# MLP second matmul: the last chunk's plain and seven-product units interleaved, with the norm hand-off and start-up engine choices adjusted

A Trainium2 kernel in Tile, reviewed for correctness before it was run.

## The reference

~~~python
import jax, jax.numpy as jnp
from jax import lax
import numpy as np
D_MODEL = 2048
BATCH = 1
SEQ = 256
DEPTH = 2
CHUNK = 64
N_MIXERS = 2
N_HEADS = 16
HEAD_DIM = D_MODEL // N_HEADS
Q_BLOCK = 128
SGU_CHUNK = 128
SGU_WIDTH = D_MODEL
SGU_GROUPS = 16
SGU_GROUP_DIM = SGU_WIDTH // SGU_GROUPS
D_FF = 4 * D_MODEL
N_FOX = (DEPTH + 1) // 2
N_SGU = DEPTH // 2
EPS = 1e-6
NEG_INF = -1e30
kernel_name = "fox_gmlp_interleaved_hybrid"
def rmsnorm(x, g):
    xf = x.astype(jnp.float32)
    y = xf * lax.rsqrt(jnp.mean(xf * xf, axis=-1, keepdims=True) + EPS)
    return (y * g.astype(jnp.float32)).astype(x.dtype)
def forgetting_attention(h, w_in, b_f, g_q, g_k, w_out):
    B, S, _ = h.shape
    proj = h @ w_in
    q, k, v, f_logit = jnp.split(proj, [D_MODEL, 2 * D_MODEL, 3 * D_MODEL], axis=-1)
    q = q.reshape(B, S, N_HEADS, HEAD_DIM)
    k = k.reshape(B, S, N_HEADS, HEAD_DIM)
    v = v.reshape(B, S, N_HEADS, HEAD_DIM)
    q = rmsnorm(q, g_q).astype(jnp.float32) * (HEAD_DIM ** -0.5)
    k = rmsnorm(k, g_k).astype(jnp.float32)
    log_f = jax.nn.log_sigmoid((f_logit + b_f).astype(jnp.float32))
    c = jnp.cumsum(log_f, axis=1).transpose(0, 2, 1)
    outs = []
    for i in range(S // Q_BLOCK):
        q0 = i * Q_BLOCK
        kend = q0 + Q_BLOCK
        qb = q[:, q0:kend]
        kb = k[:, :kend]
        vb = v[:, :kend]
        s = jnp.einsum('bqhd,bkhd->bhqk', qb, kb)
        s = s + (c[:, :, q0:kend, None] - c[:, :, None, :kend])
        q_pos = q0 + jnp.arange(Q_BLOCK)
        k_pos = jnp.arange(kend)
        mask = k_pos[None, :] <= q_pos[:, None]
        s = jnp.where(mask[None, None], s, NEG_INF)
        p = jax.nn.softmax(s, axis=-1)
        outs.append(jnp.einsum('bhqk,bkhd->bqhd', p.astype(vb.dtype), vb))
    o = jnp.concatenate(outs, axis=1).reshape(B, S, D_MODEL)
    return o @ w_out
def spatial_gating(h, w_in, b_in, g_v, w_s, b_s, w_out):
    B, S, _ = h.shape
    uv = jax.nn.gelu(h @ w_in + b_in)
    u, v = jnp.split(uv, 2, axis=-1)
    n_chunks = S // SGU_CHUNK
    v = v.reshape(B, n_chunks, SGU_CHUNK, SGU_GROUPS, SGU_GROUP_DIM)
    v = rmsnorm(v, g_v)
    tril = jnp.tril(jnp.ones((SGU_CHUNK, SGU_CHUNK), dtype=bool))
    w_causal = jnp.where(tril[None], w_s, jnp.zeros_like(w_s))
    mixed = jnp.einsum('gts,bnsgd->bntgd', w_causal, v)
    mixed = mixed + b_s.T[None, None, :, :, None]
    gated = u * mixed.reshape(B, S, SGU_WIDTH)
    return gated @ w_out
def squared_relu_mlp(h, w1, w2):
    a = jax.nn.relu(h @ w1)
    return (a * a) @ w2
def setup_inputs(seed: int = 0) -> dict:
    key = jax.random.key(seed)
    ks = jax.random.split(key, 20)
    f32 = jnp.float32
    d_in = D_MODEL ** -0.5
    x = jax.random.normal(ks[0], (BATCH, SEQ, D_MODEL), f32)
    g_mix = 1.0 + 0.05 * jax.random.normal(ks[1], (DEPTH, D_MODEL), f32)
    g_mlp = 1.0 + 0.05 * jax.random.normal(ks[2], (DEPTH, D_MODEL), f32)
    fox_w_in = d_in * jax.random.normal(ks[3], (N_FOX, D_MODEL, 3 * D_MODEL + N_HEADS), f32)
    fox_b_f = jnp.linspace(2.0, 6.0, N_HEADS, dtype=f32)[None, :] + 0.1 * jax.random.normal(ks[4], (N_FOX, N_HEADS), f32)
    fox_g_q = 1.0 + 0.05 * jax.random.normal(ks[5], (N_FOX, HEAD_DIM), f32)
    fox_g_k = 1.0 + 0.05 * jax.random.normal(ks[6], (N_FOX, HEAD_DIM), f32)
    fox_w_out = d_in * jax.random.normal(ks[7], (N_FOX, D_MODEL, D_MODEL), f32)
    sgu_w_in = d_in * jax.random.normal(ks[8], (N_SGU, D_MODEL, 2 * SGU_WIDTH), f32)
    sgu_b_in = 0.02 * jax.random.normal(ks[9], (N_SGU, 2 * SGU_WIDTH), f32)
    sgu_g_v = 1.0 + 0.05 * jax.random.normal(ks[10], (N_SGU, SGU_GROUPS, SGU_GROUP_DIM), f32)
    sgu_w_s = 0.5 * SGU_CHUNK ** -0.5 * jax.random.normal(ks[11], (N_SGU, SGU_GROUPS, SGU_CHUNK, SGU_CHUNK), f32)
    sgu_b_s = 1.0 + 0.1 * jax.random.normal(ks[12], (N_SGU, SGU_GROUPS, SGU_CHUNK), f32)
    sgu_w_out = SGU_WIDTH ** -0.5 * jax.random.normal(ks[13], (N_SGU, SGU_WIDTH, D_MODEL), f32)
    mlp_w1 = d_in * jax.random.normal(ks[14], (DEPTH, D_MODEL, D_FF), f32)
    mlp_w2 = 0.5 * D_FF ** -0.5 * jax.random.normal(ks[15], (DEPTH, D_FF, D_MODEL), f32)
    return {"x": x, "g_mix": g_mix, "g_mlp": g_mlp,
            "fox_w_in": fox_w_in, "fox_b_f": fox_b_f, "fox_g_q": fox_g_q, "fox_g_k": fox_g_k, "fox_w_out": fox_w_out,
            "sgu_w_in": sgu_w_in, "sgu_b_in": sgu_b_in, "sgu_g_v": sgu_g_v, "sgu_w_s": sgu_w_s, "sgu_b_s": sgu_b_s, "sgu_w_out": sgu_w_out,
            "mlp_w1": mlp_w1, "mlp_w2": mlp_w2}
def reference(x, g_mix, g_mlp, fox_w_in, fox_b_f, fox_g_q, fox_g_k, fox_w_out,
              sgu_w_in, sgu_b_in, sgu_g_v, sgu_w_s, sgu_b_s, sgu_w_out, mlp_w1, mlp_w2):
    for i in range(DEPTH):
        h = rmsnorm(x, g_mix[i])
        j = i // N_MIXERS
        if i % N_MIXERS == 0:
            x = x + forgetting_attention(h, fox_w_in[j], fox_b_f[j], fox_g_q[j], fox_g_k[j], fox_w_out[j])
        else:
            x = x + spatial_gating(h, sgu_w_in[j], sgu_b_in[j], sgu_g_v[j], sgu_w_s[j], sgu_b_s[j], sgu_w_out[j])
        h = rmsnorm(x, g_mlp[i])
        x = x + squared_relu_mlp(h, mlp_w1[i], mlp_w2[i])
    return x
_drawn_inputs = setup_inputs
def setup_inputs(seed=0):
    import zlib
    import numpy as np
    out = dict(_drawn_inputs(seed))
    spreads = {}
    factors = {'fox_g_q': 3.941, 'fox_g_k': 4.481, 'sgu_b_in': 5.017, 'sgu_g_v': 6.966}
    for name, (base, spread) in spreads.items():
        noise = np.random.default_rng([zlib.crc32(name.encode()), seed]).standard_normal(out[name].shape)
        drawn = base * np.exp(spread * noise) if base else spread * noise
        out[name] = __import__('jax').numpy.asarray(drawn.astype(out[name].dtype))
    for name, factor in factors.items():
        out[name] = (out[name] * factor).astype(out[name].dtype)
    return out
~~~

## The kernel before

This version passed the check below.

Parts that the change does not touch are left out, as marked.

~~~python
from contextlib import ExitStack
import concourse.bass as bass
import concourse.tile as tile
from concourse import mybir
from concourse.masks import make_identity
F32 = mybir.dt.float32
F32R = mybir.dt.float32r
AF = mybir.ActivationFunctionType
ALU = mybir.AluOpType
AX = mybir.AxisListType
P = 128
D = 2048
S = 256
NT = S // P
KB = D // P
HEADS = 16
HD = D // HEADS
DFF = 4 * D
NSL = 512
GH = 4
EPS = 1e-6
NEG_INF = -1e30
C_GMIX0, C_GMLP0, C_GMIX1, C_GMLP1 = 0, 16, 32, 48
C_GQ, C_GK, C_GV, C_BU, C_BF = 64, 65, 66, 82, 98
N_PAR = 114
HALF = 1024
STAGE_BUFS = 4
SPLIT_BUFS = 4
SPLIT_AHEAD = 3
LOAD_AHEAD = SPLIT_AHEAD + STAGE_BUFS - 1
MC = 8
UNITS = (2, 2, 2, 2, 2, 2, 2, 0)
class Build:
    def __init__(self, tc, ins, out):
        self.tc, self.nc, self.ins, self.out = tc, tc.nc, ins, out
        self.halves = []
        self.steps = []
        self.sums = {}
        self.quads = {}
        self.tasks = {}
        self.split = {}
        self.staged = {}
    def load(self, i):
        if i >= len(self.halves) or i in self.staged or callable(self.halves[i]):
            return
        st = self.p_stage.tile([P, HALF], F32, name="w_stage")
        self.staged[i] = st
# ... lines 48 to 50 left out
    def sum_up(self, i):
        for fn in self.sums.get(i, ()):
            fn()
    def split_hi(self, i):
        if i >= len(self.halves):
            return
        if callable(self.halves[i]):
            self.staged[i] = self.halves[i]()
        hi = self.p_split.tile([P, HALF], F32R, name="w_hi", bufs=SPLIT_BUFS + 1)
        self.split[i] = [hi, None]
        for sl in self.pieces(i):
            self.nc.scalar.copy(out=hi[:, sl], in_=self.staged[i][:, sl])
    def split_lo(self, i):
        if i >= len(self.halves):
            return
        st, hi = self.staged[i], self.split[i][0]
        lo = self.split[i][1] = self.p_split.tile([P, HALF], F32R, name="w_lo")
        for sl in self.pieces(i):
            self.nc.vector.tensor_tensor(out=lo[:, sl], in0=st[:, sl], in1=hi[:, sl].bitcast(F32), op=ALU.subtract)
    def pieces(self, i):
        n = 2 if i < 2 else 1
        w = HALF // n
        return [slice(j * w, (j + 1) * w) for j in range(n)]
    def at(self, step, fn):
        self.tasks.setdefault(step, []).append(fn)
    def unit_x(self, chunks, opnd, done, by_token=False):
        nc = self.nc
        acc = []
        for c, src in enumerate(chunks):
            for h in range(2):
                i = len(self.halves)
                self.halves.append(src[:, h * HALF:(h + 1) * HALF])
                def work(i=i, k0=c * 4 + h * 2):
                    if not acc:
                        acc.extend(self.acc() for _ in range(NT))
                    hi, lo = self.split[i]
                    o = getattr(self, opnd)
                    order = [(k, t) for k in range(2) for t in range(NT)]
                    if by_token and k0 == KB - 2:
                        order.sort(key=lambda kt: kt[1])
                    for k, t in order:
                        kb = k0 + k
                        ws = slice(k * NSL, (k + 1) * NSL)
                        xh = o[:, kb, 0, t * P:(t + 1) * P]
                        xl = o[:, kb, 1, t * P:(t + 1) * P]
                        nc.tensor.matmul(out=acc[t], lhsT=xh, rhs=hi[:, ws], start=(kb == 0), stop=False)
                        nc.tensor.matmul(out=acc[t], lhsT=xh, rhs=lo[:, ws], start=False, stop=False)
                        nc.tensor.matmul(out=acc[t], lhsT=xl, rhs=hi[:, ws], start=False, stop=(kb == KB - 1))
                self.steps.append(work)
        last = len(self.steps) - 1
        self.at(last, lambda: done(acc, last))
        return last
    def mm_w(self, i, acc, kb, opnd):
        nc = self.nc
# ... lines 105 to 107 left out
        nc.tensor.matmul(out=acc, lhsT=hi[:, ws], rhs=o[:, kb, :, :].rearrange("p a s -> p (a s)"),
                         start=(kb == 0), stop=False)
        nc.tensor.matmul(out=acc[:, 0:S], lhsT=lo[:, ws], rhs=o[:, kb, 0, :], start=False, stop=(kb == KB - 1))
    def chunk_w(self, src, opnd, done):
        i = len(self.halves)
        self.halves += [src[:, 0:HALF], src[:, HALF:]]
        acc = []
        for h in range(2):
            def work(h=h):
                if not acc:
                    acc.append(self.acc())
                for kb in range(8 * h, 8 * h + 8):
                    self.mm_w(i + h, acc[0], kb, opnd)
            self.steps.append(work)
        last = len(self.steps) - 1
        self.at(last, lambda: done(acc[0], last))
        return last
    def acc(self):
        return self.p_acc.tile([P, NSL], F32, name="acc")
    def aux(self):
        return self.p_aux.tile([P, NSL], F32, name="aux")
    def rsqrt(self, ss, n, inv, name):
        nc = self.nc
        v = self.small.tile([P, n], F32, name=name + "_v")
        r = self.small.tile([P, n], F32, name=name)
        nc.vector.tensor_scalar(out=v, in0=ss, scalar1=inv, scalar2=EPS, op0=ALU.mult, op1=ALU.add)
        nc.gpsimd.tensor_tensor(out=r, in0=v, in1=self.mhalf[:, 0:n], op=ALU.pow)
        return r
    def square_sum(self, ss, t, n):
        junk = self.tmp.tile([P, 2, S], F32, name="m_a").rearrange("p a s -> p (a s)")
        self.nc.scalar.activation(out=junk, in_=self.x[:, t, n * NSL:(n + 1) * NSL], func=AF.Square,
                                  accum_out=ss[:, t, n:n + 1])
    def total_rsqrt(self, ss, key):
        tot = self.small.tile([P, NT], F32, name="tot_" + key)
        self.nc.vector.tensor_reduce(out=tot, in_=ss, axis=AX.X, op=ALU.add)
        self.r[key] = self.rsqrt(tot, NT, 1.0 / D, "r_" + key)
    def h_init(self, i):
        for k in (2 * i, 2 * i + 1):
            self.put_scaled(self.xT[:, k * S:(k + 1) * S], C_GMIX0, k)
    def put_scaled(self, src, gcol, kb):
        nc = self.nc
        g = self.par[:, gcol + kb:gcol + kb + 1]
        hi, lo = self.H[:, kb, 0, :], self.H[:, kb, 1, :]
        nc.scalar.activation(out=hi, in_=src, func=AF.Copy, scale=g)
        nc.vector.scalar_tensor_tensor(out=lo, in0=src, scalar=g, in1=hi.bitcast(F32), op0=ALU.mult, op1=ALU.subtract)
    def put_parts(self, src, hi, lo):
        nc = self.nc
        nc.scalar.copy(out=hi, in_=src)
        nc.vector.tensor_tensor(out=lo, in0=src, in1=hi.bitcast(F32), op=ALU.subtract)
    def residual(self, n, acc, scale, out=False):
        nc = self.nc
        for t in range(NT):
            w = NSL // 2 if out and n == 3 else NSL
            for a in range(0, NSL, w):
                c0 = n * NSL + a
                xs, part = self.x[:, t, c0:c0 + w], acc[t][:, a:a + w]
                if scale is None:
                    nc.vector.tensor_tensor(out=xs, in0=part, in1=xs, op=ALU.add)
                else:
                    nc.vector.scalar_tensor_tensor(out=xs, in0=part, scalar=scale[:, t:t + 1], in1=xs,
                                                   op0=ALU.mult, op1=ALU.add)
                if out:
                    nc.sync.dma_start(out=self.out[t * P:(t + 1) * P, c0:c0 + w], in_=xs)
    def next_norm(self, n, step, gcol, key):
        nc = self.nc
        if n == 0:
            self.ss[key] = self.small.tile([P, NT, 4], F32, name="ss_" + key)
# ... lines 175 to 217 left out
    def alloc_a(self):
        self.A = self.p_a.tile([P, KB, 2, S], F32R, name="A")
    def x_norm(self):
        nc = self.nc
        ss = self.small.tile([P, NT, 4], F32, name="ss_mix0")
# ... lines 223 to 230 left out
    def fox_f(self):
        nc = self.nc
        wf = self.att.tile([P, GH, S + P], F32, name="scores").rearrange("p h s -> p (h s)")
        wf = wf[:, 0:KB * HEADS].rearrange("p (k h) -> p k h", h=HEADS)
        nc.sync.dma_start(out=wf, in_=self.ins["fox_f"].rearrange("p (k h) -> p k h", h=HEADS))
        f = self.att.tile([P, KB, 2, HEADS], F32R, name="f_parts")
        sel = self.small.tile([2 * HEADS, HEADS], F32, name="sel")
        z = self.att.tile([P, GH, S + P], F32, name="probsT").rearrange("p h s -> p (h s)")[0:2 * HEADS, 0:2 * S]
# ... lines 239 to 258 left out
    def fox_f_gate(self):
        nc = self.nc
        n = NT * HEADS
        T = lambda name: self.small.tile([P, n], F32, name=name)
# ... lines 263 to 278 left out
    def fox_c(self):
# ... lines 280 to 286 left out
        self.c = self.small.tile([P, NT * HEADS], F32, name="c_tok")
# ... lines 288 to 291 left out
        nct = self.att.tile([P, GH, P], F32, name="tt0").rearrange("p h s -> p (h s)")[0:HEADS, 0:S]
        nc.vector.tensor_scalar(out=nct, in0=pt[0:HEADS, 0:S], scalar1=-1.0, scalar2=None, op0=ALU.mult)
        nc.gpsimd.dma_start(out=self.c_dram, in_=nct)
    def fox_bias(self, g):
        nc = self.nc
        self.cb = self.att.tile([P, GH, S], F32, name="cb")
        rows = self.c_dram[g * GH:(g + 1) * GH, :].rearrange("h s -> (h s)").unsqueeze(0)
        nc.gpsimd.dma_start(out=self.cb.rearrange("p h s -> p (h s)"), in_=rows.broadcast_to([P, GH * S]))
    def fox_mask(self):
        nc, cb = self.nc, self.cb
        t0 = self.t0 = self.att.tile([P, GH, P], F32, name="tt0")
# ... lines 303 to 305 left out
    def fox_qk(self, g, w, acc, step):
# ... lines 307 to 309 left out
        q = self.att.tile([P, NT * GH, HD], F32, name="qk_nat")
        sq = self.att.tile([P, NT * GH, HD], F32, name="qk_sq")
# ... lines 312 to 315 left out
        ss = self.small.tile([P, NT * GH], F32, name="ss_qk")
        nc.vector.tensor_reduce(out=ss, in_=sq, axis=AX.X, op=ALU.add)
        r = self.rsqrt(ss, NT * GH, 1.0 / HD, "r_qk")
        qT = self.att.tile([P, GH, S], F32, name=nm + "T")
# ... lines 320 to 322 left out
        def transposes():
            for hp in range(2):
# ... lines 325 to 332 left out
                else:
                    nc.vector.tensor_scalar(out=o, in0=ps, scalar1=self.par[:, C_GK:C_GK + 1], scalar2=None,
                                            op0=ALU.mult)
        self.at(step + 1, norm)
        self.at(step + 3, transposes)
        if w == 0:
            self.at(step + (5 if g == 0 else 4), lambda: self.fox_bias(g))
    def fox_v(self, g, acc, step):
        r0 = self.r["mix0"]
        self.v = self.att.tile([P, NT, GH * HD], F32, name="v_nat")
        for t in range(NT):
            self.nc.scalar.activation(out=self.v[:, t, :], in_=acc[t], func=AF.Copy, scale=r0[:, t:t + 1])
    def fox_scores(self, g, hp):
        nc = self.nc
        if hp == 0:
            self.s = self.att.tile([P, GH, S + P], F32, name="scores")
# ... lines 349 to 363 left out
    def fox_softmax(self, g):
        nc, s = self.nc, self.s
        parts = (slice(0, P), slice(P, P + S))
        nmax = self.small.tile([P, 2, GH], F32, name="nmax")
        den = self.small.tile([P, 2, GH], F32, name="den")
        rden = self.small.tile([P, 2, GH], F32, name="rden")
# ... lines 370 to 381 left out
    def fox_pT(self, g, hp):
        nc = self.nc
        if hp == 0:
            self.pT = self.att.tile([P, GH, S + P], F32, name="probsT")
# ... lines 386 to 391 left out
    def fox_av(self, g, hp):
        nc = self.nc
        ps = self.aux()
        for j in range(2):
            h = 2 * hp + j
            nc.tensor.matmul(out=ps[:, j * S:(j + 1) * S], lhsT=self.v[:, 0, h * HD:(h + 1) * HD],
                             rhs=self.pT[:, h, 0:S], start=True, stop=False)
            nc.tensor.matmul(out=ps[:, j * S + P:(j + 1) * S], lhsT=self.v[:, 1, h * HD:(h + 1) * HD],
                             rhs=self.pT[:, h, S:S + P], start=False, stop=True)
        kb = g * GH + 2 * hp
        src = ps.rearrange("p (h s) -> p h s", s=S)
        self.put_parts(src, self.A[:, kb:kb + 2, 0, :], self.A[:, kb:kb + 2, 1, :])
    def out_proj(self, name, gcol, key):
        for n in range(4):
            def done(acc, step, n=n):
                self.residual(n, acc, None)
                tr = self.next_norm(n, step, gcol, key)
                self.at(step + (2 if n < 3 else 1), tr)
            self.unit_x([self.ins[name][n * 4 + c] for c in range(4)], "A", done)
    def pair_w3(self, srcs, done, late=False):
        nc = self.nc
        i = len(self.halves)
        acc = []
        index = {}
        def run(parts, new):
            for c, h in new:
                index[c, h] = len(self.halves)
                self.halves.append(srcs[c][:, h * HALF:(h + 1) * HALF])
            def work():
                if not acc:
                    if late:
                        acc.extend(self.acc()[:, 0:S] for _ in range(2))
                    else:
                        bank = self.acc()
                        acc.extend((bank[:, 0:S], bank[:, S:2 * S], bank))
                for c, a, b in parts:
                    for kb in range(a, b):
                        hi, lo = self.split[index[c, kb // 8]]
                        ws = slice((kb % 8) * P, (kb % 8 + 1) * P)
                        xh, xl = self.H[:, kb, 0, :], self.H[:, kb, 1, :]
                        nc.tensor.matmul(out=acc[c], lhsT=hi[:, ws], rhs=xh, start=(kb == 0), stop=False)
                        nc.tensor.matmul(out=acc[c], lhsT=hi[:, ws], rhs=xl, start=False, stop=False)
                        nc.tensor.matmul(out=acc[c], lhsT=lo[:, ws], rhs=xh, start=False, stop=(kb == KB - 1))
            self.steps.append(work)
        if late:
            run([(0, 0, 8)], [(0, 0)])
            yield
            run([(0, 8, 12), (1, 0, 4)], [(0, 1)])
            yield
            run([(1, 4, 12)], [(1, 0)])
            yield
            run([(0, 12, 16), (1, 12, 16)], [(1, 1)])
        else:
            for c in range(2):
                for h in range(2):
                    run([(c, 8 * h, 8 * h + 8)], [(c, h)])
                    if (c, h) != (1, 1):
                        yield
        self.at(len(self.steps) - 1, lambda: done(acc))
        yield
    def relu2(self, c, p):
        nc = self.nc
        rb2 = self.rb.unsqueeze(1).broadcast_to([P, 2, S])
        def done(acc):
            a = self.tmp.tile([P, 2, S], F32, name="m_a")
            if len(acc) == 3:
                nc.vector.scalar_tensor_tensor(out=a, in0=acc[2].rearrange("p (b s) -> p b s", s=S), scalar=0.0, in1=rb2,
                                               op0=ALU.max, op1=ALU.mult)
            else:
                for j in range(2):
                    nc.vector.scalar_tensor_tensor(out=a[:, j, :], in0=acc[j], scalar=0.0, in1=self.rb,
                                                   op0=ALU.max, op1=ALU.mult)
            nc.scalar.activation(out=a, in_=a, func=AF.Square)
            o = self.A[:, 8 * (c % 2):8 * (c % 2) + 8, :, :].rearrange("p (q k) a s -> p q k a s", q=2)[:, :, p, :, :]
            nc.scalar.copy(out=o[:, :, 0, :], in_=a)
            self.at(self.now + 1, lambda: self.quarters(c, p, a, o))
        return done
    def quarters(self, c, p, a, o):
        nc = self.nc
        nc.vector.tensor_tensor(out=o[:, :, 1, :], in0=a, in1=o[:, :, 0, :].bitcast(F32), op=ALU.subtract)
        if not (self.by_sums(c, 0) or self.by_sums(c, 1)):
            return
        s = self.sp.tile([P, 4, P], F32, name="sums")
        a11, a21, a12, a22 = a[:, 0, 0:P], a[:, 0, P:S], a[:, 1, 0:P], a[:, 1, P:S]
        nc.vector.tensor_tensor(out=s[:, 0], in0=a22, in1=a21, op=ALU.subtract)
        nc.vector.scalar_tensor_tensor(out=s[:, 1], in0=s[:, 0], scalar=-1.0, in1=a11, op0=ALU.mult, op1=ALU.subtract)
        nc.vector.tensor_tensor(out=s[:, 2], in0=a11, in1=a21, op=ALU.subtract)
        nc.vector.tensor_tensor(out=s[:, 3], in0=a12, in1=s[:, 1], op=ALU.add)
        d = self.SC[:, c % 2, p, :, :, :]
        nc.scalar.copy(out=d[:, :, 0, :], in_=s)
        self.at(self.now + 1, lambda: nc.vector.tensor_tensor(out=d[:, :, 1, :], in0=s, in1=d[:, :, 0, :].bitcast(F32),
                                                              op=ALU.subtract))
    def token_r(self, key):
        nc = self.nc
        r = self.r[key]
        dg = self.tmp.tile([P, 2, S], F32, name="m_a")[:, 0, :]
        for t in range(NT):
            nc.vector.tensor_scalar(out=dg[:, t * P:(t + 1) * P], in0=self.ident, scalar1=r[:, t:t + 1], scalar2=None,
                                    op0=ALU.mult)
        ps = self.aux()
        nc.tensor.matmul(out=ps[:, 0:S], lhsT=self.UO[:, P:2 * P], rhs=dg, start=True, stop=True)
        nc.scalar.copy(out=self.rb, in_=ps[:, 0:S])
    def add_x(self, t, n, bank, op=ALU.add, out=False):
        for a in range(0, NSL, NSL // 2 if out == 2 else NSL):
            w = NSL // 2 if out == 2 else NSL
            xs = self.x[:, t, n * NSL + a:n * NSL + a + w]
            self.nc.vector.tensor_tensor(out=xs, in0=xs, in1=bank[:, a:a + w], op=op)
            if out:
                self.nc.sync.dma_start(out=self.out[t * P:(t + 1) * P, n * NSL + a:n * NSL + a + w], in_=xs)
    def w2_quad(self, l, c, n, q):
        return self.ins["w2"][((l * MC + c) // 2 * 4 + n) * 4 + c % 2 * 2 + q]
    def sum_unit(self, l, c, u, out):
        nc = self.nc
        n0, n1 = 2 * u, 2 * u + 1
        bank, quad = {}, {}
        first, last = {}, {}
        def blk(q, t):
            def get(k):
                b = 8 * (c % 2) + 4 * q + k
                return self.A[:, b, 0, t * P:(t + 1) * P], self.A[:, b, 1, t * P:(t + 1) * P]
            return get
        def summed(n):
            return lambda k: (self.SC[:, c % 2, k, n, 0, :], self.SC[:, c % 2, k, n, 1, :])
        plan = (("p1", "Q", 0, "b11", blk(0, 0), ((0, n0, ALU.add),)),
                ("p3", "C12", 0, "b22", summed(3), ((0, n1, ALU.add),)),
                ("p2", "C11", 0, "b21", blk(1, 0), ((0, n0, ALU.add),)),
                ("p6", "Q", 1, "b22", summed(1), ((1, n0, ALU.add),)),
                ("p7", "R", 0, "b11", summed(2), ((1, n1, ALU.subtract),)),
                ("p5", "Q", 2, "b12", summed(0), ((0, n1, ALU.subtract), (1, n1, ALU.subtract))),
                ("p4", "R", 1, "b21", blk(1, 1), ((1, n0, ALU.add),)))
        ends = ((0, n0, "C11"), (0, n1, "Q"), (1, n0, "R"), (1, n1, "Q"))
        for name, bname, before, b, x, adds in plan:
            for j in range(2):
                i = len(self.halves)
                self.halves.append(lambda b=b, j=j: quad[b][:, j * HALF:(j + 1) * HALF])
                def work(i=i, j=j, bname=bname, before=before, x=x):
                    if bname not in bank:
                        bank[bname] = self.aux() if bname in "QR" else self.acc()
                    hi, lo = self.split[i]
                    for k in range(2):
                        xh, xl = x(2 * j + k)
                        ws = slice(k * NSL, (k + 1) * NSL)
                        for m, (s, w) in enumerate(((xh, hi), (xh, lo), (xl, hi))):
                            nc.tensor.matmul(out=bank[bname], lhsT=s, rhs=w[:, ws], start=(before == j == k == m == 0),
                                             stop=(j == k == 1 and m == 2), skip_group_check=True)
                self.steps.append(work)
                step = len(self.steps) - 1
                first.setdefault(name, step)
                last[name] = step
                if j == 1:
                    for t, n, op in adds:
                        self.at(step + 1, lambda t=t, n=n, op=op, bname=bname: self.add_x(
                            t, n, bank[bname], op, out and (t, n, bname) in ends))
                yield
        def load(b, n, q):
            t = quad[b] = self.sp.tile([P, 2 * HALF], F32, name=b)
            nc.sync.dma_start(out=t, in_=self.w2_quad(l, c, n, q))
        ahead = dict(b11=9, b22=9, b21=9, b12=13)
        for b, n, q, use, free in (("b11", n0, 0, "p1", "p7"), ("b22", n1, 1, "p3", "p6"), ("b21", n0, 1, "p2", "p4"),
                                   ("b12", n1, 0, "p2", "p5")):
            step = max(first[use] - SPLIT_AHEAD - ahead[b], self.free.get(b, 0), 0)
            self.quads.setdefault(step, []).append(lambda b=b, n=n, q=q: load(b, n, q))
            self.free[b] = last[free] - SPLIT_AHEAD + 1
            if b == "b12":
                self.quads.setdefault(step + 3, []).append(lambda: nc.gpsimd.dma_start(
                    out=quad["b12"], in_=self.w2_quad(l, c, n0, 0), accum_op=ALU.add))
        def sums(o, x, y, op):
            return lambda: nc.vector.tensor_tensor(out=quad[o], in0=quad[x], in1=quad[y], op=op)
        def dma_sum(o, x):
            return lambda: nc.gpsimd.dma_start(out=quad[o], in_=quad[x], accum_op=ALU.add)
        t2 = first["p6"] - 1
        self.sums.setdefault(t2, []).append(sums("b22", "b22", "b12", ALU.add))
        self.sums.setdefault(first["p7"] - 1, []).append(sums("b11", "b22", "b11", ALU.subtract))
        self.sums.setdefault(t2 + 2, []).append(dma_sum("b21", "b22"))
        assert t2 > last["p3"] and t2 + 1 > last["p2"] and first["p7"] - 1 > last["p1"]
    def plain_unit(self, l, c, u, out, ended):
        nc = self.nc
        for n in (2 * u, 2 * u + 1):
            acc = []
            for q in range(2):
                for h in range(2):
                    i = len(self.halves)
                    self.halves.append(self.w2_quad(l, c, n, q)[:, h * HALF:(h + 1) * HALF])
                    def work(i=i, q=q, h=h, acc=acc, n=n):
                        if not acc:
                            acc.extend(self.acc() for _ in range(NT))
                        hi, lo = self.split[i]
                        order = [(k, t) for k in range(2) for t in range(NT)]
                        if out and n == 3 and q == h == 1:
                            order.sort(key=lambda kt: kt[1])
                        for k, t in order:
                            b = 8 * (c % 2) + 4 * q + 2 * h + k
                            xh, xl = (self.A[:, b, a, t * P:(t + 1) * P] for a in range(2))
                            ws = slice(k * NSL, (k + 1) * NSL)
                            for m, (s, w) in enumerate(((xh, hi), (xh, lo), (xl, hi))):
                                nc.tensor.matmul(out=acc[t], lhsT=s, rhs=w[:, ws], start=(q == h == k == m == 0),
                                                 stop=(q == h == k == 1 and m == 2))
                    self.steps.append(work)
                    if (q, h) == (1, 1):
                        step = len(self.steps) - 1
                        def done(acc=acc, n=n, step=step):
                            for t in range(NT):
                                self.add_x(t, n, acc[t], out=out and (2 if n == 3 else 1))
                            if ended:
                                ended(n, step)
                        self.at(step, done)
                    yield
    def by_sums(self, c, u):
        return UNITS[c] > u
    def second(self, l, c, out, ended):
        for u in range(2):
            if self.by_sums(c, u):
                yield from self.sum_unit(l, c, u, out)
            else:
                yield from self.plain_unit(l, c, u, out, ended)
    def first(self, l, c):
        for p in range(4):
            b = (l * MC + c) * 8 + p
            yield from self.pair_w3([self.ins["w1"][b], self.ins["w1"][b + 4]], self.relu2(c, p), late=c == p == 0)
    @staticmethod
    def merge(a, na, b, nb):
        i = j = 0
        while i < na or j < nb:
            if j >= nb or (i < na and i * nb <= j * na):
                next(a)
                i += 1
            else:
                next(b)
                j += 1
        for g in (a, b):
            assert next(g, None) is None
    def mlp(self, l, key, gcol, nkey):
        s0 = len(self.steps)
        self.free = dict.fromkeys(("b11", "b12", "b21", "b22"), s0 + 1)
        def begin():
            self.end_mix()
            self.sp = self.mix()
            self.SC = self.sp.tile([P, 2, 4, 4, 2, P], F32R, name="SC")
        self.at(s0, begin)
        self.at(s0 + 2, lambda: self.token_r(key))
        def ended(n, step):
            self.at(step + 2, self.next_norm(n, step, gcol, nkey))
        for _ in self.first(l, 0):
            pass
        for c in range(MC):
            n2 = sum(14 if self.by_sums(c, u) else 8 for u in range(2))
            end = c == MC - 1
            g2 = self.second(l, c, end and nkey is None, ended if end and nkey is not None else None)
            if c < MC - 1:
                self.merge(self.first(l, c + 1), 16, g2, n2)
                continue
            for j in range(n2):
                next(g2)
            assert next(g2, None) is None
            e = len(self.steps) - 1
            if self.by_sums(c, 0) and nkey is not None:
                for n in range(2):
                    self.at(e - 5 + n, lambda n=n, e=e: self.at(e - 3 + n, self.next_norm(n, 0, gcol, nkey)))
    def sgu(self):
        nc, ins = self.nc, self.ins
        s0 = len(self.steps)
        self.at(s0 - 11, self.sgu_load)
        for n in range(4):
            self.unit_x([ins["sgu_v"][n * 4 + c] for c in range(4)], "H",
                        lambda acc, step, n=n: self.sgu_v(n, acc, step))
        self.at(s0 + 14, lambda: self.token_r("mix1"))
        for kb in range(16):
            self.chunk_w(ins["sgu_u"][kb], "H", lambda acc, step, kb=kb: self.sgu_u(kb, acc, step))
        self.out_proj("sgu_out", C_GMLP1, "mlp1")
    def sgu_load(self):
# ... lines 662 to 664 left out
        self.wsT = self.sg.tile([P, 16, P], F32, name="wsT")
        nc.sync.dma_start(out=self.wsT, in_=self.ins["sgu_ws"])
        self.mixT = self.sg.tile([P, 16, S], F32, name="mixT")
        nc.vector.tensor_tensor(out=self.wsT, in0=self.wsT,
                                in1=self.UO[:, 0:P].unsqueeze(1).broadcast_to([P, 16, P]), op=ALU.mult)
    def sgu_v(self, n, acc, step):
        nc = self.nc
        r = self.r["mix1"]
        bv = self.sg.tile([P, NSL], F32, name="bv")
        bs = self.sg.tile([P, 4, P], F32, name="bs")
        nc.scalar.dma_start(out=bv, in_=self.ins["sgu_bv"][n])
        nc.scalar.dma_start(out=bs, in_=self.ins["sgu_bs"][n])
        v = self.sg.tile([P, NT, 4, HD], F32, name="v_sg")
        sq = self.sg.tile([P, NT, 4, HD], F32, name="v_sq")
# ... lines 679 to 683 left out
        ss = self.small.tile([P, NT * 4], F32, name="ss_v")
# ... lines 685 to 692 left out
        def mix():
            for gp in range(2):
# ... lines 695 to 700 left out
                for j in range(2):
                    g = 2 * gp + j
                    gv = self.par[:, C_GV + 4 * n + g:C_GV + 4 * n + g + 1]
                    nc.vector.scalar_tensor_tensor(
                        out=self.mixT[:, 4 * n + g, :].rearrange("p (t s) -> p t s", t=NT),
# ... lines 706 to 710 left out
    def sgu_u(self, kb, acc, step):
        nc = self.nc
        part = self.tmp.tile([P, 2, S], F32, name="m_a")[:, 0, :]
        a = self.sg.tile([P, S], F32, name="u_a", bufs=3)
# ... lines 715 to 717 left out
        def gelu():
            nc.scalar.activation(out=a, in_=a, func=AF.Gelu_apprx_tanh, bias=self.par[:, C_BU + kb:C_BU + kb + 1])
        def gate():
            nc.vector.tensor_tensor(out=a, in0=a, in1=self.mixT[:, kb, :], op=ALU.mult)
# ... lines 722 to 726 left out
    def run(self):
        tc, nc, ins = self.tc, self.nc, self.ins
        with ExitStack() as ctx:
            pool = lambda name, bufs, **kw: ctx.enter_context(tc.tile_pool(name=name, bufs=bufs, **kw))
# ... lines 731 to 740 left out
            self.mix = lambda: mix.enter_context(tc.tile_pool(name="mix", bufs=1))
# ... lines 742 to 744 left out
            self.H = const.tile([P, KB, 2, S], F32R, name="H")
            self.x = const.tile([P, NT, D], F32, name="x_res")
            self.par = const.tile([P, N_PAR], F32, name="par")
            self.c_dram = dram.tile([HEADS, S], F32, name="c_dram")
            self.ident = const.tile([P, P], F32, name="ident")
            self.tri = const.tile([P, P], F32, name="tri")
            self.UO = const.tile([P, 2 * P], F32, name="UO")
            self.mhalf = const.tile([P, 8], F32, name="mhalf")
            self.gq = const.tile([P, 1], F32, name="gq")
            self.rb = const.tile([P, S], F32, name="rb")
            self.fox()
            self.out_proj("fox_out", C_GMLP0, "mlp0")
            self.mlp(0, "mlp0", C_GMIX1, "mix1")
            self.sgu()
            self.mlp(1, "mlp1", None, None)
            staged = [i for i, src in enumerate(self.halves) if not callable(src)]
            self.loads = {}
            for m, i in enumerate(staged):
                if m >= LOAD_AHEAD:
                    self.loads.setdefault(staged[m - STAGE_BUFS] - SPLIT_AHEAD + 1, []).append(i)
            with tc.manual_schedule():
                nc.gpsimd.dma_start(out=self.par, in_=ins["par"])
                xT = self.xT = self.p_a.tile([P, 2 * KB * S], F32, name="A")
                for i in range(KB // 2):
                    sl = slice(2 * i * S, 2 * (i + 1) * S)
                    nc.sync.dma_start(out=xT[:, sl], in_=ins["xT"][:, sl])
                    if i < STAGE_BUFS:
                        self.load(i)
                nc.gpsimd.memset(self.UO, 1.0)
                nc.gpsimd.memset(self.mhalf, -0.5)
                nc.scalar.copy(out=self.gq, in_=self.mhalf[:, 0:1])
                warm = self.aux()
                for i in range(4):
                    nc.tensor.matmul(out=warm[:, 0:2 * P], lhsT=self.UO[:, 0:P], rhs=self.UO, start=True, stop=True)
                make_identity(nc, self.ident)
                nc.gpsimd.memset(self.tri, 0.0)
                nc.gpsimd.affine_select(out=self.tri, in_=self.tri, compare_op=ALU.is_ge, fill=NEG_INF, base=0,
                                        pattern=[[-1, P]], channel_multiplier=1)
                nc.gpsimd.affine_select(out=self.UO[:, 0:P], in_=self.UO[:, 0:P], compare_op=ALU.is_ge, fill=0.0,
                                        base=0, pattern=[[1, P]], channel_multiplier=-1)
                for i in range(STAGE_BUFS, LOAD_AHEAD):
                    self.load(i)
                for i in range(SPLIT_AHEAD):
                    self.h_init(i)
                    self.split_hi(i)
                    self.split_lo(i)
                nc.vector.tensor_scalar(out=self.gq, in0=self.par[:, C_GQ:C_GQ + 1], scalar1=float(HD) ** -0.5,
                                        scalar2=None, op0=ALU.mult)
                self.split_hi(SPLIT_AHEAD)
                i = 0
                while i < len(self.steps) or any(s >= i for s in self.tasks):
                    self.now = i
                    for fn in self.quads.get(i, ()):
                        fn()
                    for j in self.loads.get(i, ()):
                        self.load(j)
                    if i + SPLIT_AHEAD < KB // 2:
# ... lines 802 to 804 left out
                    self.split_hi(i + SPLIT_AHEAD + 1)
                    if i < len(self.steps):
                        self.steps[i]()
                    for fn in self.tasks.get(i, ()):
                        fn()
                    i += 1
def _x_chunks(w):
    n = w.shape[1] // NSL
    v = w.reshape(4, 4, P, n, NSL).transpose(3, 0, 2, 1, 4)
    return v.reshape(n * 4, P, 4 * NSL)
def _w_chunks(w):
    n = w.shape[1] // P
    return w.reshape(KB, P, n, P).transpose(2, 1, 0, 3).reshape(n, P, KB * P)
def _lay_out(i):
    import numpy as np
    cols = lambda a: np.reshape(a, (-1, P)).T
    wi = i["fox_w_in"][0]
    qkv = wi[:, :3 * D].reshape(D, 3, 4, NSL).transpose(0, 2, 1, 3).reshape(D, 3 * D)
    sw, sb = i["sgu_w_in"][0], i["sgu_b_in"][0]
    par = [cols(i["g_mix"][0]), cols(i["g_mlp"][0]), cols(i["g_mix"][1]), cols(i["g_mlp"][1]),
           cols(i["fox_g_q"][0]), cols(i["fox_g_k"][0]), cols(i["sgu_g_v"][0]), cols(sb[:D]),
           np.broadcast_to(i["fox_b_f"][0], (P, HEADS))]
    x = i["x"][0]
    a = {
        "x": x.reshape(NT, P, D).transpose(1, 0, 2).reshape(P, NT * D),
        "xT": x.T.reshape(KB, P, S).transpose(1, 0, 2).reshape(P, KB * S),
        "par": np.concatenate(par, axis=1),
        "fox_in": _x_chunks(qkv),
        "fox_f": wi[:, 3 * D:].reshape(KB, P, HEADS).transpose(1, 0, 2).reshape(P, KB * HEADS),
# ... lines 834 to 842 left out
    }
    return {k: np.ascontiguousarray(v) for k, v in a.items()}
def kernel(**inputs):
    import numpy as np
    import concourse.bacc as bacc
    from concourse.bass_utils import run_bass_kernel_spmd
    laid = _lay_out({k: np.asarray(v) for k, v in inputs.items()})
    nc = bacc.Bacc("TRN2", target_bir_lowering=False, num_devices=1)
    arrays, ins = {}, {}
    for name, a in laid.items():
        arrays[f"in_{name}"] = a
        ins[name] = nc.dram_tensor(f"in_{name}", a.shape, mybir.dt.from_np(a.dtype), kind="ExternalInput").ap()
    out = nc.dram_tensor("out_0", (S, D), F32, kind="ExternalOutput").ap()
    with tile.TileContext(nc) as tc:
        Build(tc, ins, out).run()
    r = run_bass_kernel_spmd(nc, [arrays], core_ids=[0])
    return r.results[0]["out_0"].reshape(1, S, D)
~~~

## The change

The last MLP chunk used plain products for all four output slices. It now runs a plain unit for slices 0 and 1, interleaved with a seven-product sum unit for slices 2 and 3, which saves matmuls and spreads the weight loads. The next layer's norm for slices 2 and 3 is rescheduled after the sum unit, and the final store is split only on the last product. At start-up the memsets of `UO` and `mhalf` move to VectorE and the parameter load moves to ScalarE's queue.

~~~diff
--- before.py
+++ after.py
@@ -1,5 +1,6 @@
 from contextlib import ExitStack
+from itertools import chain, islice
 import concourse.bass as bass
 import concourse.tile as tile
 from concourse import mybir
 from concourse.masks import make_identity
@@ -28,9 +29,8 @@
 SPLIT_BUFS = 4
 SPLIT_AHEAD = 3
 LOAD_AHEAD = SPLIT_AHEAD + STAGE_BUFS - 1
 MC = 8
-UNITS = (2, 2, 2, 2, 2, 2, 2, 0)
 class Build:
     def __init__(self, tc, ins, out):
         self.tc, self.nc, self.ins, self.out = tc, tc.nc, ins, out
         self.halves = []
@@ -468,10 +468,8 @@
         return done
     def quarters(self, c, p, a, o):
         nc = self.nc
         nc.vector.tensor_tensor(out=o[:, :, 1, :], in0=a, in1=o[:, :, 0, :].bitcast(F32), op=ALU.subtract)
-        if not (self.by_sums(c, 0) or self.by_sums(c, 1)):
-            return
         s = self.sp.tile([P, 4, P], F32, name="sums")
         a11, a21, a12, a22 = a[:, 0, 0:P], a[:, 0, P:S], a[:, 1, 0:P], a[:, 1, P:S]
         nc.vector.tensor_tensor(out=s[:, 0], in0=a22, in1=a21, op=ALU.subtract)
         nc.vector.scalar_tensor_tensor(out=s[:, 1], in0=s[:, 0], scalar=-1.0, in1=a11, op0=ALU.mult, op1=ALU.subtract)
@@ -518,9 +516,9 @@
                 ("p6", "Q", 1, "b22", summed(1), ((1, n0, ALU.add),)),
                 ("p7", "R", 0, "b11", summed(2), ((1, n1, ALU.subtract),)),
                 ("p5", "Q", 2, "b12", summed(0), ((0, n1, ALU.subtract), (1, n1, ALU.subtract))),
                 ("p4", "R", 1, "b21", blk(1, 1), ((1, n0, ALU.add),)))
-        ends = ((0, n0, "C11"), (0, n1, "Q"), (1, n0, "R"), (1, n1, "Q"))
+        ends = {(0, n0, "C11"): 1, (0, n1, "Q"): 1, (1, n0, "R"): 2, (1, n1, "Q"): 1}
         for name, bname, before, b, x, adds in plan:
             for j in range(2):
                 i = len(self.halves)
                 self.halves.append(lambda b=b, j=j: quad[b][:, j * HALF:(j + 1) * HALF])
@@ -540,9 +538,9 @@
                 last[name] = step
                 if j == 1:
                     for t, n, op in adds:
                         self.at(step + 1, lambda t=t, n=n, op=op, bname=bname: self.add_x(
-                            t, n, bank[bname], op, out and (t, n, bname) in ends))
+                            t, n, bank[bname], op, out and ends.get((t, n, bname), 0)))
                 yield
         def load(b, n, q):
             t = quad[b] = self.sp.tile([P, 2 * HALF], F32, name=b)
             nc.sync.dma_start(out=t, in_=self.w2_quad(l, c, n, q))
@@ -576,10 +574,8 @@
                         if not acc:
                             acc.extend(self.acc() for _ in range(NT))
                         hi, lo = self.split[i]
                         order = [(k, t) for k in range(2) for t in range(NT)]
-                        if out and n == 3 and q == h == 1:
-                            order.sort(key=lambda kt: kt[1])
                         for k, t in order:
                             b = 8 * (c % 2) + 4 * q + 2 * h + k
                             xh, xl = (self.A[:, b, a, t * P:(t + 1) * P] for a in range(2))
                             ws = slice(k * NSL, (k + 1) * NSL)
@@ -590,21 +586,13 @@
                     if (q, h) == (1, 1):
                         step = len(self.steps) - 1
                         def done(acc=acc, n=n, step=step):
                             for t in range(NT):
-                                self.add_x(t, n, acc[t], out=out and (2 if n == 3 else 1))
+                                self.add_x(t, n, acc[t], out=out)
                             if ended:
                                 ended(n, step)
                         self.at(step, done)
                     yield
-    def by_sums(self, c, u):
-        return UNITS[c] > u
-    def second(self, l, c, out, ended):
-        for u in range(2):
-            if self.by_sums(c, u):
-                yield from self.sum_unit(l, c, u, out)
-            else:
-                yield from self.plain_unit(l, c, u, out, ended)
     def first(self, l, c):
         for p in range(4):
             b = (l * MC + c) * 8 + p
             yield from self.pair_w3([self.ins["w1"][b], self.ins["w1"][b + 4]], self.relu2(c, p), late=c == p == 0)
@@ -627,27 +615,24 @@
             self.end_mix()
             self.sp = self.mix()
             self.SC = self.sp.tile([P, 2, 4, 4, 2, P], F32R, name="SC")
         self.at(s0, begin)
-        self.at(s0 + 2, lambda: self.token_r(key))
+        self.at(s0 + 3, lambda: self.token_r(key))
         def ended(n, step):
             self.at(step + 2, self.next_norm(n, step, gcol, nkey))
         for _ in self.first(l, 0):
             pass
         for c in range(MC):
-            n2 = sum(14 if self.by_sums(c, u) else 8 for u in range(2))
-            end = c == MC - 1
-            g2 = self.second(l, c, end and nkey is None, ended if end and nkey is not None else None)
             if c < MC - 1:
-                self.merge(self.first(l, c + 1), 16, g2, n2)
+                second = chain(self.sum_unit(l, c, 0, False), self.sum_unit(l, c, 1, False))
+                self.merge(self.first(l, c + 1), 16, second, 28)
                 continue
-            for j in range(n2):
-                next(g2)
-            assert next(g2, None) is None
-            e = len(self.steps) - 1
-            if self.by_sums(c, 0) and nkey is not None:
-                for n in range(2):
-                    self.at(e - 5 + n, lambda n=n, e=e: self.at(e - 3 + n, self.next_norm(n, 0, gcol, nkey)))
+            out = nkey is None
+            self.merge(self.plain_unit(l, c, 0, out, None if out else ended), 8, self.sum_unit(l, c, 1, out), 14)
+            if not out:
+                e = len(self.steps) - 1
+                for n in range(2, 4):
+                    self.at(e - 1 + n, lambda n=n, e=e: self.at(e + 1 + n, self.next_norm(n, 0, gcol, nkey)))
     def sgu(self):
         nc, ins = self.nc, self.ins
         s0 = len(self.steps)
         self.at(s0 - 11, self.sgu_load)
@@ -762,17 +747,17 @@
             for m, i in enumerate(staged):
                 if m >= LOAD_AHEAD:
                     self.loads.setdefault(staged[m - STAGE_BUFS] - SPLIT_AHEAD + 1, []).append(i)
             with tc.manual_schedule():
-                nc.gpsimd.dma_start(out=self.par, in_=ins["par"])
+                nc.scalar.dma_start(out=self.par, in_=ins["par"])
+                nc.vector.memset(self.UO, 1.0)
+                nc.vector.memset(self.mhalf, -0.5)
                 xT = self.xT = self.p_a.tile([P, 2 * KB * S], F32, name="A")
                 for i in range(KB // 2):
                     sl = slice(2 * i * S, 2 * (i + 1) * S)
                     nc.sync.dma_start(out=xT[:, sl], in_=ins["xT"][:, sl])
                     if i < STAGE_BUFS:
                         self.load(i)
-                nc.gpsimd.memset(self.UO, 1.0)
-                nc.gpsimd.memset(self.mhalf, -0.5)
                 nc.scalar.copy(out=self.gq, in_=self.mhalf[:, 0:1])
                 warm = self.aux()
                 for i in range(4):
                     nc.tensor.matmul(out=warm[:, 0:2 * P], lhsT=self.UO[:, 0:P], rhs=self.UO, start=True, stop=True)
~~~

## The check

The check is the build for the chip, then a run in the instruction-level simulator with its race detector on. The run must end, and the outputs must be finite and agree with the reference within bounds. The ways it can end:

A. it passes
B. a data race: two accesses to the same memory (SBUF, PSUM or DRAM) that nothing orders, a PSUM bank conflict among them
C. a semaphore race: a wait that different increments can meet, or an increment or clear that is not ordered with a wait and can change what the wait sees
D. deadlock or hang: instructions wait on each other for ever, whether the build finds the cycle, the simulator stops, or the run times out
E. NaN or inf turns up in an output or on the way
F. wrong values: finite, but they differ from the reference by more than the check allows
G. a read of memory that was never written or still holds another tile's data, or an access out of bounds
H. the build refuses the kernel: no space, an operand or instruction that the hardware rules do not allow, or a check of the builder such as low-precision accumulation
I. the chip stops the program with an error

## The review, before the run

**Merged order.** With `merge(plain, 8, sum, 14)` and f the first step of chunk 7, the plain steps fall at f, f+3, f+6, f+9, f+11, f+14, f+17 and f+20. The sum steps are p1 at f+1 and f+2, p3 at f+4 and f+5, p2 at f+7 and f+8, p6 at f+10 and f+12, p7 at f+13 and f+15, p5 at f+16 and f+18, and p4 at f+19 and f+21. The asserts hold: t2 = f+9 is greater than f+5, f+10 is greater than f+8, and f+12 is greater than f+2.

**Quad slots, safe.** Chunk 6's last p7, p5 and p4 steps are f-7, f-4 and f-1. The reloads are therefore emitted at f-9 (b11), f-8 (b22), f-6 (b12) and f-3 (b21). Each comes after the old tile's last `split_lo` and before the new tile's first `split_hi`.

**SC and A, safe.** The last `quarters` runs at f-1 and the low parts of SC follow at f. The first SC read is at f+4.

**PSUM.** The plain unit holds two `acc` banks while C12 and C11 take one each, so four are live at most. Q and R take two `aux` banks beside the transposes. The pool sizes are not shown, but four and four fits.

**Adds and stores, safe.** Each key in `ends` is the last add for its (t, n). The value 2 reaches only the p4 add, and `False == 2` is false elsewhere.

**Norm hand-off.** `next_norm(2)` runs at e+1 = f+22, behind p4's `add_x`, which was registered earlier for the same step. The transposes at f+24 and f+25 precede the reads of kb 8 at f+26 and kb 12 at f+28. H is free because the last `first` step is f-2. One doubt remains: `next_norm(n, 0, ...)` now passes step 0 for n = 3. If its hidden body schedules `total_rsqrt` from `step`, that task never runs.

**Moved `token_r`, safe.** It is registered at s0+3 before `relu2`'s `done` for that step, so `rb` is written before it is read.

**Start-up, safe.** Ordinary tile dependencies cover the memsets and the `par` load.

**Mix pool lifetime, least trusted.** `sgu` is unchanged and still says `self.at(s0 - 11, self.sgu_load)`. Its s0 is f+22, so `sgu_load` runs among the tasks of f+11. It writes `wsT` from `self.sg`, and the opening lines of `sgu_load` are not shown.

The space shows that `self.sg` must replace `self.sp`:
- SC is 32 KiB, the four quads are 32 KiB and `sums` is 2 KiB, so `sp` takes 66 KiB.
- H, x, A, the stage tiles and the split tiles take about 132 KiB before constants and temporaries.
- `sg` needs about 39 KiB more.
- The Trainium skill ("SBUF — State Buffer") gives about 208 KiB usable per partition, so the two pools cannot coexist.

`begin` uses `self.end_mix()` and then `self.mix()`, and `sgu_load` almost surely does the same. Formerly the last 16 steps were plain and `sp` was dead by then. The offset 11 also fits a sum unit followed by eight plain steps, where p5's last step is exactly s0-11.

Now `sp` is still in use after f+11. PE reads SC at f+12, f+13, f+15, f+16 and f+18. `split_lo` reads b11, b12 and b21 on VectorE up to f+18.

The SGU load also puts a VectorE multiply, `out=self.wsT, in0=self.wsT`, at f+11. VectorE issues in order, so this multiply sits ahead of those `split_lo` instructions. It waits for the `wsT` DMA, and that DMA waits for the old pool's bytes. The bytes are freed only after p5's matmuls and the later splits, and those splits stand behind the multiply. That is a cycle, and it arises in layer 0. Under `manual_schedule` nothing can be reordered to break it.

If the framework instead rejects use of a tile whose pool has closed, the result is H. If it frees the bytes at close, the result is G or B.

A 5%, B 5%, C 1%, D 55%, E 1%, F 4%, G 11%, H 17%, I 1%.

Forecast: D

## The result

The version deadlocked.

~~~text
DeadlockException: Deadlock detected!
  line 841, in kernel: with tile.TileContext(nc) as tc:
~~~

## The repair

A later version passed the same check. Against the failing version:

~~~diff
--- before.py
+++ after.py
@@ -629,35 +629,35 @@
             out = nkey is None
             self.merge(self.plain_unit(l, c, 0, out, None if out else ended), 8, self.sum_unit(l, c, 1, out), 14)
             if not out:
                 e = len(self.steps) - 1
                 for n in range(2, 4):
                     self.at(e - 1 + n, lambda n=n, e=e: self.at(e + 1 + n, self.next_norm(n, 0, gcol, nkey)))
     def sgu(self):
         nc, ins = self.nc, self.ins
         s0 = len(self.steps)
-        self.at(s0 - 11, self.sgu_load)
+        self.at(s0 + 1, self.sgu_load)
         for n in range(4):
             self.unit_x([ins["sgu_v"][n * 4 + c] for c in range(4)], "H",
                         lambda acc, step, n=n: self.sgu_v(n, acc, step))
         self.at(s0 + 14, lambda: self.token_r("mix1"))
         for kb in range(16):
             self.chunk_w(ins["sgu_u"][kb], "H", lambda acc, step, kb=kb: self.sgu_u(kb, acc, step))
         self.out_proj("sgu_out", C_GMLP1, "mlp1")
     def sgu_load(self):
         nc = self.nc
         self.end_mix()
         self.sg = self.mix()
         self.wsT = self.sg.tile([P, 16, P], F32, name="wsT")
         nc.sync.dma_start(out=self.wsT, in_=self.ins["sgu_ws"])
         self.mixT = self.sg.tile([P, 16, S], F32, name="mixT")
-        nc.vector.tensor_tensor(out=self.wsT, in0=self.wsT,
-                                in1=self.UO[:, 0:P].unsqueeze(1).broadcast_to([P, 16, P]), op=ALU.mult)
+        self.at(self.now + 5, lambda: nc.vector.tensor_tensor(
+            out=self.wsT, in0=self.wsT, in1=self.UO[:, 0:P].unsqueeze(1).broadcast_to([P, 16, P]), op=ALU.mult))
     def sgu_v(self, n, acc, step):
         nc = self.nc
         r = self.r["mix1"]
         bv = self.sg.tile([P, NSL], F32, name="bv")
         bs = self.sg.tile([P, 4, P], F32, name="bs")
         nc.scalar.dma_start(out=bv, in_=self.ins["sgu_bv"][n])
         nc.scalar.dma_start(out=bs, in_=self.ins["sgu_bs"][n])
         v = self.sg.tile([P, NT, 4, HD], F32, name="v_sg")
         sq = self.sg.tile([P, NT, 4, HD], F32, name="v_sq")
~~~

## Which parts matter

Each of these was run through the same check:

- only the part of the repair at lines 638 to 638 (from `self.at(s0 - 11, self.sgu_load)`) of the failing version: passed the check
- only the part of the repair at lines 653 to 654 (from `nc.vector.tensor_tensor(out=self.wsT, in0=self.wsT,`) of the failing version: deadlocked, as before

## Why

The fault is the unchanged line `self.at(s0 - 11, self.sgu_load)` together with the new schedule of the last chunk. `sgu_load` closes the old mix pool and opens a new one with `self.end_mix()` and `self.sg = self.mix()`. It then writes the first tile of the new pool with `nc.sync.dma_start(out=self.wsT, in_=self.ins["sgu_ws"])`. That is safe when every use of `self.sp` lies earlier in code order.

Before the change it did. `UNITS` ended in 0, so the last chunk was sixteen plain steps and `quarters` returned before touching `self.sp`. With f as the last chunk's first step, s0 was f+16 and the load ran at f+5. Chunk 6's sum units had finished by f-1.

After the change the chunk is `merge(plain, 8, sum, 14)`, which is 22 steps. So s0 is f+22 and `sgu_load` runs among the tasks of f+11. The sum unit is then in its middle. By the merge rule, p6 has its second half at f+12, p7 is at f+13 and f+15, p5 at f+16 and f+18, and p4 at f+19 and f+21. All of these but p4 still read `SC`. The splits of p5 and p4 still read b12 and b21. The calls `self.split_hi(i + SPLIT_AHEAD + 1)` place the high splits up to f+17. If the omitted lines call `split_lo(i + SPLIT_AHEAD)`, the last low split is at f+18.

So in code order the waiter is the `wsT` DMA at f+11, and the holders' last accesses come after it, up to f+18. The DMA waits for space that the tiles of `self.sp` hold, and the code runs under `tc.manual_schedule()`. The multiply on `wsT`, emitted at once on VectorE, closes one concrete circle:
- The multiply waits for the DMA, and the DMA waits for the old tiles.
- The old tiles wait for later matmuls.
- Those matmuls wait for `split_lo` instructions behind the multiply on the same in-order engine.

The exception is reported at `with tile.TileContext(nc) as tc:` and not at `run_bass_kernel_spmd`. It was therefore raised when the block exits and the build schedules the kernel, before any simulation.

The runs of parts decide what cures it. Moving only the registration to `self.at(s0 + 1, self.sgu_load)` passed. That puts the hand-over at f+23, after every read of `SC` and of the quads, so nothing the DMA waits for comes later. This removes the cause and does not merely quiet the check.

Deferring only the multiply to `self.now + 5` still deadlocked. With the load still at f+11, the multiply lands at f+16, while the DMA still precedes its holders' last accesses in code order. The p4 split of b21, at f+18 by the same count, still stands behind the multiply. This part of the repair is not needed for the check. It keeps VectorE from standing on the `wsT` DMA, which is a matter of speed (not run).

The evidence does not settle two things. One is whether the old pool is released tile by tile or as a whole. The other is whether the circle that the build found closes through VectorE (in the run with only the multiply deferred, through the b21 split) or through the fixed emission order alone. By the count, and with `split_lo` placed as supposed above, `s0 - 4` is the earliest registration with no use of `self.sp` after it (not run).

The other changes in the version, such as the `ends` values, `token_r`, the start-up engines and `next_norm(n, 0, ...)`, stand unchanged in the version that passed. None of those named moves the hand-over or a printed use of `self.sp`.

## On a chip

The build stops, so no program reaches a chip. If the same order were written with explicit waits, the DMA waiting for the last use of `SC`, b11, b12 or b21, it would hang there too, because VectorE's queue is strict FIFO (the Trainium skill, "PSUM — Partial Sum Buffer"). Without the waits, the `wsT` load could overwrite data that p5 and p4 still read wherever the pools share bytes; this rests on the code's order, and no run shows it.

## The review in hindsight

The review was right, and the deciding step was to recount a line that the change did not touch: "Its s0 is f+22, so `sgu_load` runs among the tasks of f+11." It set that against the merged positions of p6 to p4 and showed that `SC`, b11, b12 and b21 were still read later. It also inferred from a space sum that `sg` must take `sp`'s place, which the repair's context lines confirm.

The review closed its cycle through the multiply: "those splits stand behind the multiply." Deferring the multiply by five steps alone still deadlocked, which does not refute that cycle: by the review's own count the last `split_lo` at f+18 is still behind a multiply moved to f+16. What cured it was moving the whole `sgu_load` registration.

Its doubt about `next_norm(n, 0, ...)` was harmless. The repaired version keeps the line and passed. The old version's deferred call with step 0 is no evidence, since `UNITS` ended in 0 and `by_sums(c, 0)` was false for the last chunk.

## What to carry to other kernels

When a change alters the length or content of a phase, recompute every offset counted back from its end, including those in functions that the diff leaves alone. Where one pool replaces another under a fixed schedule, list the last use of every tile in the old pool and check that the new pool's first write comes after all of them in code order. Deferring a consumer of the new tile is no substitute for that check: here a deferral of five steps, with the write left before the old tiles' last uses, still deadlocked.
